# A change to a kernel

A Trainium2 kernel in Tile. Each change is traced through the code before it is run; then its result is given, and at the end why.

## The inputs

From the reference program:

~~~python
D_MODEL = 1024
BATCH = 1
SEQ = 512
DEPTH = 2
MLA_HEADS = 8
MLA_NOPE = 64
MLA_ROPE = 32
MLA_V = 64
MLA_Q_RANK = 256
MLA_KV_RANK = 128
ROPE_BASE = 10000.0
Q_BLOCK = 128
POS_MAX_OFFSET = 4096
MLSTM_HEADS = 4
MLSTM_DH = 64
MLSTM_CHUNK = 64
M_INIT = -1e30
SSD_HEADS = 4
SSD_HEADDIM = 64
SSD_GROUPS = 2
SSD_HPG = SSD_HEADS // SSD_GROUPS
SSD_STATE = 128
SSD_CONV = 5
SSD_CHUNK = 128
MLA_OUT = MLA_HEADS * MLA_V
MLSTM_W = MLSTM_HEADS * MLSTM_DH
SSD_INNER = SSD_HEADS * SSD_HEADDIM
MIX_WIDTH = MLA_OUT + MLSTM_W + SSD_INNER
SSD_CONV_DIM = SSD_INNER + 2 * SSD_GROUPS * SSD_STATE
IN_SIZES = (MLA_Q_RANK, MLA_KV_RANK, MLA_ROPE,
            MLSTM_W, MLSTM_W, MLSTM_W, MLSTM_W, 4 * MLSTM_HEADS,
            SSD_INNER, SSD_CONV_DIM, 2 * SSD_HEADS)
IN_WIDTH = sum(IN_SIZES)
N_GROUPS = 4
EXPERTS_PER_GROUP = 4
N_EXPERTS = N_GROUPS * EXPERTS_PER_GROUP
TOP_K = 2
D_EXPERT = 256
DEEPNORM_ALPHA = (2 * DEPTH) ** 0.25
DEEPNORM_BETA = (8 * DEPTH) ** -0.25
def setup_inputs(seed=0):
    out = dict(first_inputs(seed))
    for name, value in second_inputs(seed + 1).items():
        if name != "x":
            out[name + "_2"] = value
    return out
def setup_inputs(seed=0):
    import zlib
    import numpy as np
    out = dict(_drawn_inputs(seed))
    spreads = {}
    factors = {'mla_q_norm': 8.0,
     'mla_kv_norm': 8.0,
     'mlstm_norm': 6.533,
     'ssd_conv_b': 3.964,
     'ssd_d': 8.0,
     'ssd_norm': 4.462,
     'router_group_b': 5.733,
     'router_expert_b': 7.81}
    for name, (base, spread) in spreads.items():
        noise = np.random.default_rng([zlib.crc32(name.encode()), seed]).standard_normal(out[name].shape)
        drawn = base * np.exp(spread * noise) if base else spread * noise
        out[name] = __import__('jax').numpy.asarray(drawn.astype(out[name].dtype))
    for name, factor in factors.items():
        out[name] = (out[name] * factor).astype(out[name].dtype)
    return out
~~~

## The kernel

This version passes the check below. Parts that the changes do not touch are left out, as marked.

~~~python
import math
from contextlib import ExitStack
import numpy as np
import concourse.bass as bass
import concourse.tile as tile
from concourse import mybir
from concourse._compat import with_exitstack
from concourse.masks import make_identity
F32 = mybir.dt.float32
F16 = mybir.dt.float16
BF16 = mybir.dt.bfloat16
I32 = mybir.dt.int32
AF = mybir.ActivationFunctionType
ALU = mybir.AluOpType
AX = mybir.AxisListType
PSUM = bass.MemoryType.PSUM
DRAM = bass.MemoryType.DRAM
P = 128
T = 512
NT = 4
D = 1024
KD = 8
DEPTH = 2
AS = 16.0
NEG = -1.0e30
ALPHA = (2 * DEPTH) ** 0.25
NEXP = 16
CAP = 128
def pow2(fan_in):
    return float(2 ** round(math.log2(8.0 * math.sqrt(fan_in))))
WS_IN = pow2(1024)
WS_UQ = pow2(256)
WS_UKV = pow2(128)
# ... lines 34 to 39 stand in the diff
        self.tap = tap or (lambda *a: None)
        p = lambda name, bufs, **k: ctx.enter_context(self.pool(name, bufs, **k))
        self.cst = p("cst", 1)
        self.wst = p("wst", 2)
        self.wsp = p("wsp", 4)
        self.xtp = p("xtp", 1)
        self.sm = p("sm", 2)
        self.ps = p("ps", 1, space=PSUM)
        self.drg = p("drg", 1, space=DRAM)
        self.xT = self.xT_tiles(self.xtp, "xT")
        self.xn = "xn"
        self.consts()
    def pool(self, name, bufs=1, **k):
        return self.tc.tile_pool(name=name, bufs=bufs, reuse_waits="tile", **k)
    def acc(self, name="acc", tag=None):
        self.turn = not getattr(self, "turn", False)
        return self.ps.tile([P, 512], F32, tag=tag or ("acc" if self.turn else "acm"), name=name, bufs=2)
    def pss(self, name="pss"):
        return self.ps.tile([P, 512], F32, tag="s", name=name, bufs=2)
    def psx(self, name="psx"):
        return self.ps.tile([P, 512], F32, tag="acm", name=name, bufs=2)
    def pso(self, name="pso", dt=F32, n=512):
        return self.ps.tile([P, n], dt, tag="o", name=name, bufs=2)
    def consts(self):
# ... lines 64 to 71 left out
        nc.gpsimd.iota(rel, pattern=[[1, P]], base=0, channel_multiplier=-1,
# ... lines 73 to 81 left out
        sel = c.tile([8, 8], F16, name="sel0")
        nc.vector.tensor_scalar(sel, rel[:8, :8], 0.0, 256.0, op0=ALU.is_equal, op1=ALU.mult)
        self.sel = c.tile([8, 8, P], F16, name="sel")
        nc.vector.tensor_copy(self.sel, sel.unsqueeze(2).to_broadcast([8, 8, P]))
    def wstage(self, src, n, pool):
        st = pool.tile([P, 2048], F32, tag="wst", name="wst", bufs=2)
        self.nc.sync.dma_start(st[:, :n], src)
        return st
    def wsplit(self, st, n, scale, pool):
# ... lines 91 to 93 left out
        for a in range(0, n, 1024):
            b = min(n, a + 1024)
            nc.scalar.activation(wh[:, a:b], st[:, a:b], AF.Copy, scale=scale)
            nc.vector.scalar_tensor_tensor(wl[:, a:b], st[:, a:b], scale, wh[:, a:b],
                                           op0=ALU.mult, op1=ALU.subtract)
        return wh, wl
    def wload(self, src, n, scale):
        return self.wsplit(self.wstage(src, n, self.wst), n, scale, self.wsp)
    def split(self, hi, lo, src, scale=1.0):
        nc = self.nc
        self.last_act = nc.scalar.activation(hi, src, AF.Copy, scale=scale)
        nc.vector.scalar_tensor_tensor(lo, src, scale, hi, op0=ALU.mult, op1=ALU.subtract)
# ... lines 106 to 110 left out
    def rsqrt(self, name, a, n):
# ... lines 112 to 119 left out
        for _ in range(3):
# ... lines 121 to 127 left out
    def xT_tiles(self, pool, tag):
        return [pool.tile([P, KD, T], F16, tag=tag + i, name=tag + i) for i in "hl"]
    def xT_tile(self, src, t, dst, scale):
        nc = self.nc
        ts = slice(t * P, (t + 1) * P)
        for g in range(2):
            ps = self.pso("xT")
            for k in range(4):
                c = (4 * g + k) * P
                nc.tensor.transpose(ps[:, k * P:(k + 1) * P], src[:, c:c + P], self.idf)
            self.split(dst[0][:, 4 * g:4 * g + 4, ts], dst[1][:, 4 * g:4 * g + 4, ts],
                       ps.rearrange("p (k t) -> p k t", k=4), scale)
    def layernorm(self, x, src, u, g, b):
        nc = self.nc
        st = self.sm.tile([P, 2, 6], F32, name="ln_st")
        mv = self.sm.tile([P, 2], F32, name="ln_mv")
        for h in range(2):
            nc.vector.bn_stats(st[:, h, :], src[h])
        nc.vector.bn_aggr(mv, st.rearrange("p a b -> p (a b)"))
# ... lines 147 to 149 left out
        hs = [slice(h * 512, (h + 1) * 512) for h in range(2)]
        for h in range(2):
            nc.vector.scalar_tensor_tensor(x[:, hs[h]], src[h], mv[:, 0:1], g[:, hs[h]],
                                           op0=ALU.subtract, op1=ALU.mult)
        for h in range(2):
            nc.vector.scalar_tensor_tensor(x[:, hs[h]], x[:, hs[h]], rs, b[:, hs[h]], op0=ALU.mult, op1=ALU.add)
    def ln_rows(self, pool, ln, l, kind, u):
        g = self.load_row(pool, "lng", self.ap[ln + "_g"][l])
        b = self.load_row(pool, "lnb", self.ap[ln + "_b"][l])
        s = 1.0 if kind == "mix2" else AS
        if s * u != 1.0:
            self.nc.scalar.activation(g, g, AF.Copy, scale=s * u)
        if s != 1.0:
            self.nc.scalar.activation(b, b, AF.Copy, scale=s)
        return g, b
    def rms_x(self, pool, x, g):
        nc = self.nc
        xn = pool.tile([P, D], F32, tag=self.xn, name="xn", bufs=2)
        a = self.sm.tile([P, 1], F32, name="xn_a")
        nc.scalar.activation(xn, x, AF.Square, accum_out=a)
        nc.vector.tensor_scalar(a, a, 1.0 / D, 1e-6, op0=ALU.mult, op1=ALU.add)
# ... lines 171 to 173 left out
    def load_row(self, pool, name, ap, n=D):
        r = pool.tile([P, n], F32, tag=name, name=name)
        self.bcast_row(r, ap, n)
        return r
    def begin(self, kind, l):
        nx = {"kind": kind, "l": l}
        if kind != "out":
            nx["xT"] = self.xT
        if kind in ("moe", "mix2", "ffn2"):
# ... lines 183 to 188 stand in the diff
        if kind == "out":
            nc.sync.dma_start(self.out[0, t * P:(t + 1) * P, :], x)
            return
        if kind in ("mix2", "ffn2"):
            nc.scalar.dma_start(nx["res"][t * P:(t + 1) * P], x)
            self.xT_tile(self.rms_x(pool, x, g), t, nx["xT"], AS)
# ... lines 195 to 201 stand in the diff
                nc.scalar.activation(xa, x, AF.Copy, scale=ALPHA / AS)
            nc.gpsimd.tensor_tensor(xr[:, 1, :], x, xr[:, 0, :], op=ALU.subtract)
            nc.sync.dma_start(nx["rows"][t * P:(t + 1) * P, :], xr.rearrange("p a d -> p (a d)"))
            nc.sync.dma_start(nx["res"][t * P:(t + 1) * P], xa)
    def norm_gain(self, nx, pool):
        if nx["kind"] == "mix2":
            return self.load_row(pool, "ngain", self.ap["attn_g"][nx["l"]])
# ... lines 209 to 211 left out
    def mix_part(self, pool, k, src):
        ps = self.pso("mixT")
        for t in range(NT):
            self.nc.tensor.transpose(ps[:, t * P:(t + 1) * P], src[:, t, :], self.idf)
        self.split(self.mT[0][:, k, :], self.mT[1][:, k, :], ps, AS)
    def proj_out(self, l, key, cur, nx, ln=None):
        nc, tc = self.nc, self.tc
        with self.pool("po", 1) as po:
            m = self.mT
            g = self.norm_gain(nx, po)
            u = 1.0 / (AS * WS_IN)
            ws = WS_IN
            if ln is not None:
                u, ws = ALPHA * u, ws / ALPHA
                lg, lb = self.ln_rows(po, ln, l, nx["kind"], u)
            ch = [[self.wload(self.ap[key][l, h, k], 2048, ws) + (4,) for k in range(2)] for h in range(2)]
            for t in range(NT):
                x = po.tile([P, D], F32, tag="px", name="px", bufs=2)
                if ln is not None:
                    ps = [self.tm_gemm(m[0], m[1], ch[h], 512, t, "gO", res=(cur["xT"], h))
                          for h in range(2)]
                    self.layernorm(x, ps, u, lg, lb)
                else:
                    nc.scalar.dma_start(x, cur["res"][t * P:(t + 1) * P])
# ... lines 236 to 240 left out
    def bcast_row(self, dst, src_ap, n):
        self.nc.gpsimd.dma_start(dst, bass.AP(tensor=src_ap.tensor, offset=src_ap.offset,
                                              ap=[[0, dst.shape[0]], [1, n]]))
    def rope1_tables(self):
# ... lines 245 to 251 left out
        with self.pool("rp", 1) as rp:
            pi = rp.tile([P, T], I32, name="pi")
            pos = self.ap["positions"]
            nc.gpsimd.dma_start(pi, bass.AP(tensor=pos.tensor, offset=pos.offset, ap=[[0, P], [1, T]]))
# ... lines 256 to 275 left out
            ps = self.pso("tabk")
# ... lines 277 to 279 left out
    def params1(self, l):
        nc, c = self.nc, self.p1
        pr = {}
        for name, n in (("gq", 2), ("gkv", 1), ("cw", 6 * 6)):
# ... lines 284 to 289 left out
    def tm_gemm(self, xh, xl, chunks, n, t, name, tag=None, res=None):
        ps = self.acc(name, tag)
        parts = [(wh, wl, k) for wh, wl, ks in chunks for k in range(ks)]
        for i, (wh, wl, k) in enumerate(parts):
            self.mm3(ps[:, :n], xh[:, i, t * P:(t + 1) * P], xl[:, i, t * P:(t + 1) * P],
                     wh[:, k * n:(k + 1) * n], wl[:, k * n:(k + 1) * n], i == 0, i == len(parts) - 1)
            if i == 0 and res is not None:
                rows, h = res
                for j in range(4):
                    c = slice(j * P, (j + 1) * P)
# ... lines 300 to 303 left out
    def fm_gemm(self, xh, xl, chunks, n, c0, m, name, tag=None):
        ps = self.acc(name, tag)
        k0, last = 0, sum(c[2] for c in chunks) - 1
        for wh, wl, ks in chunks:
            for k in range(ks):
                kk = k0 + k
                self.mm3(ps[:m, :], wh[:, k * n + c0:k * n + c0 + m], wl[:, k * n + c0:k * n + c0 + m],
                         xh[:, kk, :], xl[:, kk, :], kk == 0, kk == last)
            k0 += ks
        return ps
    def block1(self, l, cur):
        with ExitStack() as es:
            with self.pool("p1") as self.p1:
# ... lines 317 to 322 stand in the diff
    def mixer1(self, l, cur):
        p1 = self.p1
        pr = self.params1(l)
        xh, xl = cur["xT"]
        self.mT = self.xT_tiles(p1, "mT")
        u = 1.0 / (AS * WS_IN)
        def load(key, i, n):
            return [self.wload(self.ap[key][l, i, h] if i is not None else self.ap[key][l, h],
                               4 * n, WS_IN) + (4,) for h in range(2)]
        r = lambda name: self.pool(name, side="right")
        cA = load("wA", None, 472)
        with self.pool("la") as la:
            with r("qa") as self.qa:
                with r("gp") as self.gp:
# ... lines 337 to 339 left out
                    for t in range(NT):
                        ps = self.tm_gemm(xh, xl, cA, 472, t, "gA", "acc")
                        self.nc.scalar.activation(pa[:, t, :], ps[:, :472], AF.Copy, scale=u)
# ... lines 343 to 350 left out
            with r("qm") as qm, r("m1") as m1:
                with r("s1") as self.q1, r("s2") as s2:
                    sd = self.ssd_tiles()
                    for b in (2, 4, 0, 3, 5, 1):
                        self.ssd_conv(b, pr, xh, xl, cC, cD, sd, u)
                    self.ssd_gate(xh, xl, cC, sd, u)
# ... lines 357 to 361 left out
                ml = self.mlstm_proj(qm, pr, xh, xl, cE, cB, u)
# ... lines 363 to 373 left out
    def gates1(self, l, pr, pa):
# ... lines 375 to 384 left out
        nc.scalar.activation(e, e, AF.Exp, scale=-1.0)
# ... lines 386 to 414 left out
        for nm, src in (("rowL", mt), ("rowI", mi)):
            ps = self.pso(nm)
            for t in range(NT):
                nc.tensor.transpose(ps[:, t * P:(t + 1) * P], src[:, t, :], self.idf)
            r = self.gp.tile([P, T], F32, tag="g3" if nm == "rowL" else "g4", name=nm)
            nc.scalar.activation(r, ps, AF.Copy)
            rows.append(r)
        L, I = rows
# ... lines 423 to 432 left out
        nc.vector.tensor_tensor(ub, I, cs_, op=ALU.subtract)
# ... lines 434 to 442 left out
        fr, br = slice(0, 32), slice(64, 96)
# ... lines 444 to 484 left out
        ps = self.pso("decb")
# ... lines 486 to 492 left out
        for i, src in enumerate((ub, we, mm_)):
# ... lines 494 to 502 left out
    def mla_latents(self, la, pr, pa, ss):
# ... lines 504 to 525 left out
        for j in range(4):
            ps = self.psx("cT")
            for t in range(NT):
                src = kr[:, t, :] if j == 3 else pa[:, t, j * P:(j + 1) * P]
# ... lines 530 to 537 left out
    def mla(self, p1, l, lat):
# ... lines 539 to 548 left out
        scale = 96.0 ** -0.5
        HG = 2
# ... lines 551 to 555 left out
        def project(g):
            mx = p2.tile([P, NT, HG], F32, name="mx")
# ... lines 558 to 595 left out
        ps = self.pso("mxT")
# ... lines 597 to 638 left out
    def pv(self, out, terms):
        mm = self.nc.tensor.matmul
        for i, (p, b, v) in enumerate(terms):
            bs, first, last = slice(b * P, (b + 1) * P), i == 0, i == len(terms) - 1
# ... lines 643 to 659 left out
    def ssd_conv(self, b, pr, xh, xl, cC, cD, sd, u):
        nc, p1, p2 = self.nc, self.q1, self.p2
        cw = pr["cw"].rearrange("p (b k) -> p b k", b=6)
# ... lines 663 to 676 left out
        nc.scalar.activation(th, y, AF.Tanh, scale=0.5)
# ... lines 678 to 712 left out
        ps = self.pss("diag")
# ... lines 714 to 719 left out
    def ssd_core(self, s2, m1, g, pr, sd, u):
# ... lines 721 to 724 left out
        xg = xs[:, :, gc].rearrange("p t (e d) -> p t e d", e=2)
# ... lines 726 to 744 left out
        st = s2.tile([P, NT, 2, P], F32, tag="sst", name="sst", bufs=2)
# ... lines 746 to 757 left out
        ps = self.blocks(B, C)
# ... lines 759 to 782 left out
        for half in range(2):
            ps, c = self.psx("ssI"), 0
            for t in (2 * half, 2 * half + 1):
                a, b = self.DST[t]
                n = (b - a) * P
                nc.tensor.matmul(ps[:, c:c + n], C[:, t * P:(t + 1) * P],
                                 st[:, t, a:b].rearrange("p d n -> p (d n)"), start=True, stop=True)
# ... lines 790 to 808 left out
    def mlstm_proj(self, p1, pr, xh, xl, cE, cB, u):
# ... lines 810 to 812 left out
        for i in range(4):
            ps = self.fm_gemm(xh, xl, cE, 512, i * P, P, "gE", "acc")
            x = p1.tile([P, T], F32, name="ml%d" % i)
            nc.scalar.activation(x, ps, AF.Copy, scale=u if i < 2 else u / 8.0)
            (q if i < 2 else k).append(x)
            if i >= 2:
                pt = self.psx("mkT")
                for t in range(NT):
                    nc.tensor.transpose(pt[:, t * P:(t + 1) * P], x[:, t * P:(t + 1) * P], self.idf)
                nc.scalar.activation(kt[:, i - 2], pt.rearrange("p (t f) -> p t f", t=NT), AF.Copy)
# ... lines 823 to 827 left out
        for t in range(NT):
            ps = self.tm_gemm(xh, xl, cB, 512, t, "gvo", "acc")
            nc.scalar.activation(v[:, t, :, 0:64], ps[:, 0:256].rearrange("p (h d) -> p h d", h=4), AF.Copy, scale=u)
# ... lines 831 to 833 left out
    def mlstm_head(self, p1, h, mo, q, k, kt, v, og):
        nc, p2 = self.nc, self.p2
        i, r = h // 2, slice(64 * (h % 2), 64 * (h % 2) + 64)
        if h % 2 == 0:
# ... lines 838 to 841 left out
            for d_ in range(2):
                ts = slice(P * (1 - d_), P * (4 - d_))
# ... lines 844 to 846 left out
        for d_ in range(2):
            t3 = slice(d_, d_ + 3)
            nc.vector.tensor_tensor(vw[:, t3, d_], v[:, t3, h],
                                    self.wec[:, t3, 2 * d_, h:h + 1].to_broadcast([P, 3, 66]), op=ALU.mult)
        ps, c, U = self.psx("mlU"), 0, {}
# ... lines 852 to 859 left out
        for d_ in range(2):
            ts = (1, 2, 3) if d_ == 0 else (2, 1, 0)
            step = 1 if d_ == 0 else -1
            nc.scalar.activation(self.mst[r, ts[0], d_], U[ts[0] - step, d_], AF.Copy)
# ... lines 864 to 868 left out
        ps = self.blocks(k[i][r], q[i][r])
        for d_ in range(2):
            e = dk[:, d_].rearrange("p c i -> p (c i)")
            nc.vector.tensor_tensor(e, ps, e, op=ALU.mult)
            o = self.pso("lo")
            for t in range(NT):
                inter = self.DST[t][0] <= d_ < self.DST[t][1]
                c = slice(t * 66, t * 66 + 65)
# ... lines 877 to 886 left out
            if d_ == 0:
                hs = mo[:, :, 64 * (h % 2):64 * (h % 2) + 64]
                nc.vector.tensor_tensor(hs, o3[:, :, :64], den.to_broadcast([P, NT, 64]), op=ALU.mult)
            else:
                tmp = p2.tile([P, NT, 64], F32, tag="ltmp", name="ltmp", bufs=1)
                nc.vector.tensor_tensor(tmp, o3[:, :, :64], den.to_broadcast([P, NT, 64]), op=ALU.mult)
                nc.vector.tensor_tensor(hs, hs, tmp, op=ALU.add)
    def mlstm_norm(self, i, mo, og):
# ... lines 895 to 898 left out
        nc.vector.tensor_reduce(mu, m4, axis=AX.X, op=ALU.add)
# ... lines 900 to 907 left out
        rs = self.rsqrt("ml_rs", va, 2 * NT).rearrange("p (t e) -> p t e", t=NT)
        nc.vector.tensor_tensor(m4, m4, rs.unsqueeze(3).to_broadcast([P, NT, 2, 64]), op=ALU.mult)
        nc.vector.tensor_tensor(mo, mo, og[:, :, P * i:P * i + P], op=ALU.mult)
    def moe_consts(self):
        nc, c = self.nc, self.c1
        self.tri = c.tile([P, P], F16, name="tri")
# ... lines 914 to 921 stand in the diff
                       allow_small_or_imprecise_dtypes=True)
        self.rev4 = c.tile([P, 4], F32, name="rev4")
        nc.gpsimd.iota(self.rev4, pattern=[[-1, 4]], base=4, channel_multiplier=0,
                       allow_small_or_imprecise_dtypes=True)
    def first_max(self, mp, v, name):
        nc = self.nc
        n = v.shape[2]
        m = mp.tile([P, NT, n, 1], F32, name=name + "m")
        oh = mp.tile([P, NT, n, 4], F32, name=name + "o")
        k = mp.tile([P, NT, n, 1], F32, name=name + "k")
        fl = lambda x: x.rearrange("p t n e -> p (t n) e")
        rev = self.rev4.unsqueeze(1).to_broadcast([P, NT * n, 4])
        nc.vector.tensor_reduce(m, v, axis=AX.X, op=ALU.max)
        nc.vector.tensor_tensor(oh, v, m.to_broadcast([P, NT, n, 4]), op=ALU.is_equal)
        nc.vector.tensor_tensor(fl(oh), fl(oh), rev, op=ALU.mult)
        nc.vector.tensor_reduce(k, oh, axis=AX.X, op=ALU.max)
        nc.vector.tensor_tensor(fl(oh), fl(oh), fl(k).to_broadcast([P, NT * n, 4]), op=ALU.is_equal)
        return oh, m
    def moe(self, l, cur):
        nc, tc = self.nc, self.tc
        with ExitStack() as es:
            mp = es.enter_context(self.pool("mp", 1))
            m2 = es.enter_context(self.pool("m2", 2))
            xh, xl = cur["xT"]
            xr_d = cur["rows"]
            wr = mp.tile([P, KD, 20], F32, name="wr")
            nc.gpsimd.dma_start(wr, self.ap["w_r"][l])
            wrh = mp.tile([P, KD, 20], F16, name="wrh")
            wrl = mp.tile([P, KD, 20], F16, name="wrl")
            self.split(wrh, wrl, wr, WS_IN)
            rb = mp.tile([P, 20], F32, name="rb")
            self.bcast_row(rb, self.ap["r_b"][l], 20)
            ps = self.pss("rlog")
            for t in range(NT):
                for k in range(KD):
                    self.mm3(ps[:, 20 * t:20 * t + 20], xh[:, k, t * P:(t + 1) * P], xl[:, k, t * P:(t + 1) * P],
                             wrh[:, k], wrl[:, k], k == 0, k == KD - 1)
            lg = mp.tile([P, NT, 20], F32, name="lg")
            nc.vector.scalar_tensor_tensor(lg, ps[:, :80].rearrange("p (t e) -> p t e", t=NT),
                                           1.0 / (AS * WS_IN), rb.unsqueeze(1).to_broadcast([P, NT, 20]),
                                           op0=ALU.mult, op1=ALU.add)
            lg5 = lg.rearrange("p t (g e) -> p t g e", g=5)
            oh5, m5 = self.first_max(mp, lg5, "r1")
            oh, gm = oh5[:, :, 0], m5[:, :, 0]
            s2 = mp.tile([P, NT, 4, 4], F32, name="s2")
# ... lines 967 to 969 left out
            o2, m2_ = self.first_max(mp, s2, "r2")
            msk = mp.tile([P, NT, NEXP], F32, name="msk")
            cmb = mp.tile([P, NT, NEXP], F32, name="cmb")
            mskh = mp.tile([P, NT, NEXP], F16, name="mskh")
# ... lines 974 to 978 left out
            ge = mp.tile([P, NT, 4], F32, name="gexp")
            nc.vector.tensor_tensor(ge, lg[:, :, 0:4], gm.to_broadcast([P, NT, 4]), op=ALU.subtract)
            nc.scalar.activation(ge, ge, AF.Exp)
            gp = mp.tile([P, NT, 1], F32, name="gp")
            nc.vector.tensor_reduce(gp, ge, axis=AX.X, op=ALU.add)
            nc.vector.reciprocal(gp, gp)
            w2 = mp.tile([P, NT, 4, 1], F32, name="w2")
            w1 = mp.tile([P, NT, 4, 1], F32, name="w1")
# ... lines 987 to 996 left out
            ps = self.pso("pos")
            for t in range(NT):
                for t2 in range(t + 1):
                    nc.tensor.matmul(ps[:, NEXP * t:NEXP * (t + 1)], self.tri if t2 == t else self.ones_h,
                                     mskh[:, t2], start=t2 == 0, stop=t2 == t)
            pos = mp.tile([P, NT, NEXP], F32, name="pos")
            nc.vector.tensor_copy(pos, ps[:, :NT * NEXP].rearrange("p (t e) -> p t e", t=NT))
            inb = mp.tile([P, NT, NEXP], F32, name="inb")
            nc.vector.scalar_tensor_tensor(inb, pos, float(CAP), msk, op0=ALU.is_lt, op1=ALU.mult)
            ovf = mp.tile([P, NT, NEXP], F32, name="ovf")
            nc.vector.tensor_tensor(ovf, msk, inb, op=ALU.subtract)
# ... lines 1008 to 1013 stand in the diff
            cr = mp.tile([P, NT, NEXP], F32, name="cr")
            nc.vector.tensor_scalar(cr, cmb, 4096.0, None, op0=ALU.mult)
            for i in range(1, 4):
                nc.vector.tensor_copy(V[:, :, :, i], cr)
                if i < 3:
                    nc.vector.tensor_tensor(cr, cr, V[:, :, :, i], op=ALU.subtract)
            us = 1.0 / (AS * WS_IN)
            oc = mp.tile([P, 1], F32, name="oc")
            nc.vector.tensor_reduce(oc, ovf, axis=AX.XY, op=ALU.add)
            och = mp.tile([P, 1], F16, name="och")
            nc.vector.tensor_copy(och, oc)
            ps = self.pso("ovc")
            nc.tensor.matmul(ps[:1, :1], och, self.ones_h[:, :1], start=True, stop=True)
            oi = mp.tile([1, 1], I32, name="oi")
            nc.vector.tensor_copy(oi, ps[:1, :1])
            cov = mp.tile([P, NEXP, NT], F32, name="cov")
# ... lines 1030 to 1032 left out
            st, ws = [], []
            def keep(c):
                if c % 10 >= 2 * self.EW and c < 40:
                    return self.wsp
                return self.ew[c % 10 // self.EW % 2]
            def stage(n):
                while len(st) < min(n, 3 * NEXP):
# ... lines 1040 to 1077 stand in the diff
                for i in range(2):
                    pt = self.pso("xgT", F16, 1024)
                    for k in range(KD):
                        nc.tensor.transpose(pt[:, k * P:(k + 1) * P], xg[:, i * D + k * P:i * D + (k + 1) * P],
                                            self.idh)
                    s = m2.tile([P, KD, P], F16, tag="xgt%d" % i, name="xgt%d" % i)
# ... lines 1084 to 1107 stand in the diff
                nps = front(e + 1, xt[e + 1]) if e + 1 < NEXP else None
# ... lines 1109 to 1122 stand in the diff
            return nx
    def expert_in(self, gu, xk):
        ps = self.acc("gu", "acc")
        for k in range(KD):
            hi, lo = xk(k)
            if k % 4 == 0:
                wh, wl = gu(k // 4)
            s = slice((k % 4) * 512, (k % 4 + 1) * 512)
            self.mm3(ps, hi, lo, wh[:, s], wl[:, s], k == 0, k == KD - 1)
        return ps
    def expert_out(self, m2, ps, dn, c, put):
        nc = self.nc
        us = 1.0 / (AS * WS_IN)
        th = m2.tile([P, 256], F32, tag="eth", name="eth")
        nc.scalar.activation(th, ps[:, :256], AF.Tanh, scale=0.5 * us)
        nc.vector.scalar_tensor_tensor(th, th, 1.0, ps[:, :256], op0=ALU.add, op1=ALU.mult)
        nc.vector.scalar_tensor_tensor(th, th, c, ps[:, 256:], op0=ALU.mult, op1=ALU.mult)
        pt = self.pss("hT")
        for k in range(2):
            nc.tensor.transpose(pt[:, k * P:(k + 1) * P], th[:, k * P:(k + 1) * P], self.idf)
        hh = m2.tile([P, 2, P], F16, tag="ehh", name="ehh")
        hl = m2.tile([P, 2, P], F16, tag="ehl", name="ehl")
        self.split(hh, hl, pt[:, :256].rearrange("p (k t) -> p k t", k=2), AS)
        dn = dn()
        for n in range(2):
            py = self.acc("ey", "acm")
            for k in range(2):
                s = slice(k * 1024 + n * 512, k * 1024 + (n + 1) * 512)
                self.mm3(py, hh[:, k], hl[:, k], dn[0][:, s], dn[1][:, s], k == 0, k == 1)
            put(n, py)
    def overflow(self, l, mp, m2, oi, cov, xh, xl, cur):
        nc, tc = self.nc, self.tc
        n = nc.values_load(oi[:1, :1], min_val=0, max_val=2 * T)
# ... lines 1156 to 1162 stand in the diff
                        self.split(w[0][:, h], w[1][:, h], st, scale)
                    return w
                for t in range(NT):
                    c = m2.tile([P, 1], F32, tag="ovc", name="ovc")
                    nc.vector.tensor_copy(c, cov[:, bass.ds(e, 1), t])
                    x = m2.tile([P, D], F32, tag="mx", name="mx")
                    nc.scalar.dma_start(x, cur["res"][t * P:(t + 1) * P])
                    def put(h, ps):
                        xs = x[:, h * 512:(h + 1) * 512]
                        nc.vector.scalar_tensor_tensor(xs, ps, 1.0 / (AS * WS_DN), xs, op0=ALU.mult, op1=ALU.add)
                    ps = self.expert_in(lambda i: load(self.ap["w_gu"][l, e, i], WS_IN),
                                        lambda k: (xh[:, k, t * P:(t + 1) * P], xl[:, k, t * P:(t + 1) * P]))
                    self.expert_out(m2, ps, lambda: load(self.ap["w_dn"][l, e], WS_DN), c, put)
                    nc.scalar.dma_start(cur["res"][t * P:(t + 1) * P], x)
    def rope2_tables(self):
        c = self.cst
        self.cs2 = c.tile([P, NT, 2, 32], F32, name="cs2")
        self.nc.sync.dma_start(self.cs2, self.ap["c_rope2"])
    def mixer2(self, l, cur):
        nc, tc = self.nc, self.tc
        with ExitStack() as es:
            b0 = es.enter_context(self.pool("b0", 1))
            self.mT = self.xT_tiles(b0, "mT")
            with self.pool("p2", 2) as self.p2, self.pool("b1", 1) as self.b1:
                self.ptp, self.npt = self.p2, (9, 2)
                self.mix2(l, cur)
            nx = self.begin("ffn2", l)
            self.proj_out(l, "w_out_2", cur, nx)
            return nx
    def mix2(self, l, cur):
        nc, b1 = self.nc, self.b1
        xh, xl = cur["xT"]
        u = 1.0 / (AS * WS_IN)
# ... lines 1196 to 1218 left out
        def values(ch, nh, tag, h0):
            v = self.values(b1, tag, nh, 512 // nh, h0, nh)
            for t in range(NT):
                self.put_values(v, t, self.tm_gemm(xh, xl, ch, 512, t, "gV2", "acc"), u)
            return v
        ti = table(3)
        iq = self.qk_heads(xh, xl, load(0), ti, False, True, u)
        wi = [self.wload(self.ap["w2i"][l], KD * 72, WS_IN) + (8,)]
        iw = b1.tile([P, NT, 8], F32, name="iw")
        ik = self.idx_key(xh, xl, wi, ti, u, iw)
        sc = self.idx_scores(iq, ik, iw)
        v = values(load(3), 8, "vv", 4)
        qk_m = self.qk_heads(xh, xl, load(2), table(0), True, False, u)
        td = table(1)
        qk_0 = self.qk_heads(xh, xl, load(4), td, True, False, u)
# ... lines 1234 to 1237 left out
        def dput(h, ot):
            i, m = divmod(h, 2)
            for half, o in enumerate(ot):
# ... lines 1241 to 1267 left out
        qk_1 = self.qk_heads(xh, xl, load(5), td, True, False, u)
        diff(0, qk_0)
        qk_s = self.qk_heads(xh, xl, load(1), table(2), True, False, u)
# ... lines 1271 to 1280 left out
    def diff_lambda(self, l):
# ... lines 1282 to 1290 left out
        nc.vector.tensor_reduce(s, pr, axis=AX.X, op=ALU.add)
# ... lines 1292 to 1318 left out
    def qk_heads(self, xh, xl, ch, tab, norm, all_q, u):
        nc, p2 = self.nc, self.p2
        ra = p2.tile([P, 2, NT, 4, 64], F32, tag="ra", name="ra", bufs=2)
        st = p2.tile([P, 2, NT, 4, 128], F16, tag="qst", name="qst", bufs=1)
        ss = self.sm.tile([P, 2, NT, 4], F32, tag="qkss", name="qkss")
        for t in range(NT):
            ps = self.tm_gemm(xh, xl, ch, 512, t, "gqk", "acc")
            self.rope(ra[:, :, t], ps, tab, t, 2, 4)
            if norm:
                sq = p2.tile([P, 512], F32, tag="rsq", name="rsq")
                nc.scalar.activation(sq, ps, AF.Square, scale=u)
                nc.vector.tensor_reduce(ss[:, :, t], sq.rearrange("p (a h d) -> p a h d", a=2, h=4),
                                        axis=AX.X, op=ALU.add)
# ... lines 1332 to 1337 left out
        for a in range(2):
# ... lines 1339 to 1353 left out
            else:
                sl = p2.tile([P, NT, 4, 64], F16, tag="lst", name="lst", bufs=1)
# ... lines 1356 to 1366 left out
    def idx_key(self, xh, xl, ch, tab, u, iw):
        nc, p2 = self.nc, self.p2
        st = p2.tile([P, NT, 2, 128], F16, tag="lst", name="ist", bufs=1)
# ... lines 1370 to 1417 left out
    def attend(self, qk, nh, v, vs, mask, put):
        nc, p2 = self.nc, self.p2
        q, kd, kl = qk
        scale = 64 ** -0.5
        mx = p2.tile([P, NT, nh], F32, tag="mx2", name="mx2")
# ... lines 1423 to 1458 left out
    def ffn2(self, l, cur):
        nc, tc = self.nc, self.tc
        with ExitStack() as es:
# ... lines 1462 to 1465 left out
            xh, xl = cur["xT"]
# ... lines 1467 to 1490 left out
            for n in range(2):
# ... lines 1492 to 1498 left out
                ws = [load(c) for c in range(3, 6)]
                for t in range(NT):
                    for c in range(3, 6):
                        mm(ps[t], ws[c - 3], 4 * c, 4 if c < 5 else 2, t)
                    xt = xs[t][:, n * 512:(n + 1) * 512]
# ... lines 1504 to 1532 left out
def prepare(inp):
# ... lines 1534 to 1559 left out
    cw=[]
# ... lines 1561 to 1568 left out
    def wo(w): return np.stack([np.stack([kmaj(w[l][:,h*512:(h+1)*512],8) for h in range(2)]) for l in range(DEPTH)])
# ... lines 1570 to 1574 left out
    gu=np.concatenate([i["expert_w_gate"],i["expert_w_up"]],3)
# ... lines 1576 to 1610 left out
~~~

## The check

Each version is built for the chip and then run in the instruction-level simulator with its race detector on. The run must end, and the outputs must be finite and agree with the reference within bounds. A version can fail by a data race, a semaphore race, a deadlock, NaN or inf, wrong values, a read of memory that it has not written, or a refusal by the build. The simulator fills memory that was never written with NaN and refuses most reads of bytes that still belong to an earlier tile. Tile gives a tile its slot at its first write; tiles of one tag take their slots in the order in which the code first writes them, while other ready work may be reordered; a deadlock over slots is found when the kernel is built.

## Change 1, to the kernel above

~~~diff
--- before.py
+++ after.py
@@ -34,6 +34,7 @@
 WS_DN = pow2(256)
 WS_FD = pow2(2816)
 class Kern:
+    NL = 2
     EW = 3
     def __init__(self, ctx, tc, ap, out, tap=None):
         self.ctx, self.tc, self.nc, self.ap, self.out = ctx, tc, tc.nc, ap, out
@@ -183,6 +184,7 @@
             nx["res"] = self.drg.tile([T, D], F32, name="res", bufs=2)
         if kind == "moe":
             nx["rows"] = self.drg.tile([T, 2 * D], F16, name="rows", bufs=2)
+            nx["xrow"] = []
         return nx
     def finish(self, nx, pool, t, x, g=None, scale=1.0):
         nc, kind = self.nc, nx["kind"]
@@ -195,7 +197,8 @@
             return
         self.xT_tile(x, t, nx["xT"], scale)
         if kind == "moe":
-            xr = pool.tile([P, 2, D], F16, tag="xrow", name="xrow", bufs=2)
+            xr = self.xg.tile([P, 2, D], F16, tag="xg", name="xrow")
+            nx["xrow"].append(xr)
             xa = pool.tile([P, D], F32, tag="xa", name="xa", bufs=2)
             with self.tc.issue_after(self.last_act.ins):
                 nc.scalar.activation(xr[:, 0, :], x, AF.Copy)
@@ -317,6 +320,7 @@
                 with self.pool("p2", 2) as self.p2, self.pool("dr", 1, space=DRAM) as self.dr:
                     self.mixer1(l, cur)
                 self.ew = [es.enter_context(self.pool("ew%d" % i, self.EW, side="right")) for i in range(2)]
+                self.xg = es.enter_context(self.pool("xg", 4, side="right"))
                 nx = self.begin("moe", l)
                 self.proj_out(l, "w_out", cur, nx, "ln1")
             return self.moe(l, nx)
@@ -914,8 +918,8 @@
         nc.vector.tensor_scalar(self.tri, self.m_gt, 0.0, None, op0=ALU.is_lt)
         self.ones_h = c.tile([P, P], F16, name="ones_h")
         nc.vector.memset(self.ones_h, 1.0)
-        self.iota_h = c.tile([P, P], F16, name="iota_h")
-        nc.gpsimd.iota(self.iota_h, pattern=[[1, P]], base=0, channel_multiplier=0,
+        self.iota_h = c.tile([P, T], F16, name="iota_h")
+        nc.gpsimd.iota(self.iota_h, pattern=[[1, T]], base=0, channel_multiplier=0,
                        allow_small_or_imprecise_dtypes=True)
         self.tok = c.tile([P, NT], F32, name="tok")
         nc.gpsimd.iota(self.tok, pattern=[[P, NT]], base=0, channel_multiplier=1,
@@ -1008,6 +1012,28 @@
             posm = mp.tile([P, NT, NEXP], F32, name="posm")
             nc.vector.scalar_tensor_tensor(posm, pos, 1.0, inb, op0=ALU.add, op1=ALU.mult)
             nc.vector.tensor_scalar(posm, posm, -1.0, None, op0=ALU.add)
+            def onehots(e0):
+                ohs = m2.tile([P, NT, 2, P], F16, tag="ohs", name="ohs")
+                for e in range(2):
+                    for t in range(NT):
+                        nc.vector.tensor_scalar(ohs[:, t, e], self.iota_h[:, :P], posm[:, t, e0 + e:e0 + e + 1], None,
+                                                op0=ALU.is_equal)
+                return ohs
+            def select(ohs, e):
+                xt = [m2.tile([P, KD, P], F16, tag="xgt%d" % i, name="xgt%d" % i) for i in range(2)]
+                for h in range(2):
+                    for i in range(2):
+                        ps = (self.pso, self.psx)[i]("sel")
+                        for k in range(4):
+                            c = (4 * h + k) * P
+                            for t in range(NT):
+                                nc.tensor.matmul(ps[:, k * P:(k + 1) * P], cur["xrow"][t][:, i, c:c + P], ohs[:, t, e],
+                                                 start=t == 0, stop=t == NT - 1)
+                        (nc.scalar.copy, nc.vector.tensor_copy)[i](xt[i][:, 4 * h:4 * h + 4],
+                                                                   ps.rearrange("p (k t) -> p k t", k=4))
+                return xt
+            ohs = onehots(0)
+            xt = [select(ohs, 0)]
             V = mp.tile([P, NT, NEXP, 5], F16, name="V")
             nc.gpsimd.memset(V[:, :, :, 4], 1.0)
             nc.vector.tensor_copy(V[:, :, :, 0], self.tok.unsqueeze(2).to_broadcast([P, NT, NEXP]))
@@ -1040,38 +1066,48 @@
                     c = len(st)
                     e, i = divmod(c, 3)
                     src = self.ap["w_gu"][l, e, i] if i < 2 else self.ap["w_dn"][l, e]
-                    st.append(self.wstage(src, 2048, self.wst if c in (6, 7) or c >= 10 and c % 2 else self.ew[0]))
+                    i = c - 10
+                    if i >= 0 and i % 6 < 2:
+                        s = self.xtp.tile([P, 2048], F32, tag=("xTh", "xTl")[i % 6], name="wst")
+                        nc.sync.dma_start(s, src)
+                        st.append(s)
+                    else:
+                        st.append(self.wstage(src, 2048, self.wst if c in (6, 7) or i >= 0 and i % 6 in (2, 3) else self.ew[0]))
             def fetch(n):
                 while len(ws) < min(n, 3 * NEXP):
                     c = len(ws)
                     stage(c + 1)
                     ws.append(self.wsplit(st[c], 2048, WS_IN if c % 3 < 2 else WS_DN, keep(c)))
+            def front(e, xt):
+                fetch(3 * e + 3)
+                return self.expert_in(lambda i: ws[3 * e + i], lambda k: (xt[0][:, k], xt[1][:, k]))
             fetch(2 * self.EW)
             stage(10)
+            ps = front(0, xt[0])
+            xt.append(select(ohs, 1))
             self.overflow(l, mp, m2, oi, cov, xh, xl, cur)
+            stage(12)
             sidx = mp.tile([P, 2, NEXP], I32, name="sidx")
             cw = mp.tile([P, NEXP], F32, name="cwt")
-            def slots(e0, g):
-                eg = slice(e0, e0 + g)
+            row = mp.tile([P, NEXP], F32, name="row")
+            def slots(e0, ohs):
+                eg = slice(e0, e0 + 2)
                 ps = self.pss("slots")
-                ohs = m2.tile([P, NT, g, P], F16, tag="ohs", name="ohs")
-                for e in range(g):
-                    for t in range(NT):
-                        nc.vector.tensor_scalar(ohs[:, t, e], self.iota_h, posm[:, t, e0 + e:e0 + e + 1], None,
-                                                op0=ALU.is_equal)
+                for e in range(2):
                     for t in range(NT):
                         nc.tensor.matmul(ps[:, 5 * e:5 * e + 5], ohs[:, t, e], V[:, t, e0 + e],
                                          start=t == 0, stop=t == 3)
                 sl = m2.tile([P, 2, 5], F32, tag="sl", name="sl")
-                nc.vector.tensor_copy(sl[:, :g], ps[:, :5 * g].rearrange("p (e c) -> p e c", e=g))
-                nc.vector.tensor_copy(sidx[:, 0, eg], sl[:, :g, 0])
-                nc.vector.tensor_scalar(sl[:, :g, 4], sl[:, :g, 4], -1024.0, 1024.0, op0=ALU.mult, op1=ALU.add)
-                nc.vector.tensor_tensor(sidx[:, 1, eg], sl[:, :g, 4], sl[:, :g, 0], op=ALU.add)
-                nc.vector.tensor_tensor(cw[:, eg], sl[:, :g, 3], sl[:, :g, 2], op=ALU.add)
-                nc.vector.tensor_tensor(cw[:, eg], cw[:, eg], sl[:, :g, 1], op=ALU.add)
+                nc.vector.tensor_copy(sl, ps[:, :10].rearrange("p (e c) -> p e c", e=2))
+                nc.vector.tensor_copy(sidx[:, 0, eg], sl[:, :, 0])
+                nc.vector.tensor_scalar(sl[:, :, 4], sl[:, :, 4], -1024.0, 1024.0, op0=ALU.mult, op1=ALU.add)
+                nc.vector.tensor_tensor(row[:, eg], sl[:, :, 4], sl[:, :, 0], op=ALU.add)
+                nc.vector.tensor_copy(sidx[:, 1, eg], row[:, eg])
+                nc.vector.tensor_tensor(cw[:, eg], sl[:, :, 3], sl[:, :, 2], op=ALU.add)
+                nc.vector.tensor_tensor(cw[:, eg], cw[:, eg], sl[:, :, 1], op=ALU.add)
                 return nc.vector.tensor_scalar(cw[:, eg], cw[:, eg], 0.5 * us * us / 4096.0, None, op0=ALU.mult)
             def tokens(e):
-                xg = m2.tile([P, 2 * D], F16, tag="xg", name="xg", bufs=3)
+                xg = self.xg.tile([P, 2 * D], F16, tag="xg", name="xg")
                 nc.gpsimd.indirect_dma_start(out=xg, out_offset=None, in_=xr_d,
                                              in_offset=bass.IndirectOffsetOnAxis(ap=sidx[:, 0, e:e + 1], axis=0))
                 xt = []
@@ -1084,24 +1120,29 @@
                     nc.scalar.copy(s, pt.rearrange("p (k t) -> p k t", k=KD))
                     xt.append(s)
                 return xt
-            def front(e, xt):
-                fetch(3 * e + 3)
-                return self.expert_in(lambda i: ws[3 * e + i], lambda k: (xt[0][:, k], xt[1][:, k]))
             def back(e, ps):
-                yt = m2.tile([P, D], F32, tag="yt", name="yt")
+                if e < NEXP - self.NL:
+                    yt = m2.tile([P, D], F32, tag="yt", name="yt")
+                    def put(n, py):
+                        nc.scalar.activation(yt[:, n * 512:(n + 1) * 512], py, AF.Copy, scale=1.0 / (AS * WS_DN))
+                    self.expert_out(m2, ps, lambda: ws[3 * e + 2], cw[:, e:e + 1], put)
+                    nc.gpsimd.indirect_dma_start(out=cur["res"], in_=yt, in_offset=None,
+                                                 out_offset=bass.IndirectOffsetOnAxis(ap=sidx[:, 1, e:e + 1], axis=0),
+                                                 bounds_check=T - 1, oob_is_err=False, compute_op=ALU.add)
+                    return
+                y = self.ew[0].tile([P, 2, D], F16, tag="wst", name="y", bufs=2)
+                oht = m2.tile([P, 2 * T], F16, tag="ohs", name="oht")[:, :T]
+                nc.vector.tensor_scalar(oht, self.iota_h, row[:, e:e + 1], None, op0=ALU.is_equal)
                 def put(n, py):
-                    nc.scalar.activation(yt[:, n * 512:(n + 1) * 512], py, AF.Copy, scale=1.0 / (AS * WS_DN))
+                    s = slice(n * 512, (n + 1) * 512)
+                    self.split(y[:, 0, s], y[:, 1, s], py, 1.0 / WS_DN)
                 self.expert_out(m2, ps, lambda: ws[3 * e + 2], cw[:, e:e + 1], put)
-                nc.gpsimd.indirect_dma_start(out=cur["res"], in_=yt, in_offset=None,
-                                             out_offset=bass.IndirectOffsetOnAxis(ap=sidx[:, 1, e:e + 1], axis=0),
-                                             bounds_check=T - 1, oob_is_err=False, compute_op=ALU.add)
-            slots(0, 1)
-            last = slots(1, 1)
-            xt = [tokens(0), tokens(1)]
+                ys.append((oht, y))
+            last = slots(0, ohs)
             with tc.issue_after(last.ins):
                 fetch(10)
-            ps = front(0, xt[0])
-            slots(2, 2)
+            slots(2, onehots(2))
+            ys, mx = [], []
             for e in range(NEXP):
                 if e + 2 < NEXP:
                     xt.append(tokens(e + 2))
@@ -1109,14 +1150,26 @@
                 back(e, ps)
                 ps = nps
                 if e % 2 == 0 and e + 4 < NEXP:
-                    slots(e + 4, 2)
+                    slots(e + 4, onehots(e + 4))
+                if e == NEXP - self.NL - 1:
+                    for t in range(NT):
+                        x = self.xg.tile([P, D], F32, tag="xg", name="mx")
+                        nc.sync.dma_start(x, cur["res"][t * P:(t + 1) * P])
+                        mx.append(x)
+            self.xT = self.xT_tiles(self.xtp, "xT")
             nx = self.begin("mix1", l + 1) if l + 1 < DEPTH else self.begin("mix2", 0)
             gain = self.norm_gain(nx, mp)
             self.xn = "yt"
             g, b = self.ln_rows(mp, "ln2", l, nx["kind"], 1.0)
-            for t in range(NT):
-                x = m2.tile([P, D], F32, tag="mx", name="mx")
-                nc.scalar.dma_start(x, cur["res"][t * P:(t + 1) * P])
+            for t, x in enumerate(mx):
+                for h in range(2):
+                    hs = slice(h * 512, (h + 1) * 512)
+                    ps = self.acc("ysum")
+                    for i, (oht, y) in enumerate(ys):
+                        for j in range(2):
+                            nc.tensor.matmul(ps, oht[:, t * P:(t + 1) * P], y[:, j, hs],
+                                             start=i + j == 0, stop=i == self.NL - 1 and j == 1)
+                    nc.vector.scalar_tensor_tensor(x[:, hs], ps, 1.0 / AS, x[:, hs], op0=ALU.mult, op1=ALU.add)
                 self.layernorm(x, [x[:, :512], x[:, 512:]], 1.0, g, b)
                 self.finish(nx, m2, t, x, gain)
             self.xn = "xn"
@@ -1156,7 +1209,7 @@
         with tc.If(n > 0):
             with tc.For_i(0, NEXP, 1) as e:
                 def load(src, scale):
-                    w = [m2.tile([P, 2048], F16, tag="xg", name="wo", bufs=3) for _ in range(2)]
+                    w = [self.xg.tile([P, 2048], F16, tag="xg", name="wo") for _ in range(2)]
                     for h in (slice(0, D), slice(D, 2 * D)):
                         st = m2.tile([P, D], F32, tag="yt", name="wos")
                         nc.sync.dma_start(st, src[:, h])
~~~

### Trace

1. Hunks in order.
- `NL = 2` is added.
- `begin("moe")` gains the list `xrow`.
- `finish` takes `xr` from `self.xg` tag "xg" instead of a two-buffer "xrow".
- `block1` opens pool `xg`, 4 buffers, right side.
- `iota_h` widens from 128 to 512 columns.
- `onehots` and `select` are new, and experts 0 and 1 use them.
- `stage` places some weights under xtp tags "xTh"/"xTl".
- `front(0)` and the second `select` run before `overflow`, and `stage(12)` after it.
- `slots` takes its one-hots as an argument and keeps `row`.
- `tokens` draws from `self.xg`.
- `back` has a second path for the last two experts (`y` in ew[0] "wst", `oht` in "ohs").
- The residual is loaded into `mx` at e == 13, `self.xT` is made anew, and the tail adds the sum over `ys`.
- The overflow weights use `self.xg`.

2. Pool "xg". `xr` is [P,2,D] F16, 2*1024*2 = 4096 bytes. The token tile, the overflow `w` and `mx` ([P,D] F32) are also 4096. First writes: four `xr` (t = 0..3) fill all 4 slots. Does anything want a slot while they live? The last readers are the matmuls of `select(ohs, 1)`, which stand before `self.overflow`. Inside overflow, `load` makes two tiles per call: two for gu(0), two for gu(1), then two for dn, each released by its own matmuls; 4 slots suffice. `tokens(2)` at e = 0 comes later still. Closed by that order.

3. `select`. `xrow[t][:, i, c:c+P]` is [token, feature] and `ohs[:, t, e]` is [token, slot], so `lhsT.T @ rhs` gives [feature, slot]: for h = 0, k = 0, c = 0; for h = 1, k = 3, c = 896. It fills `xt[i][:, 4h:4h+4]`, the layout `front` reads as `xt[0][:, k]`. Do four groups in one bank spoil each other through `start`? Per the Trainium skill's PSUM page, a first matmul clears bits over the whole bank, not data; each slice finishes its t = 0..3 before the next begins, so no open sum loses its bits. Outputs are 512 fp32, one bank. The evacuations are ScalarE and VectorE reads of PSUM into F16 SBUF, which is legal. Unfilled slots give zeros; `posm` is -1 for tokens not in the expert, outside 0..127.

4. One-hot tiles. `ohs` is 4*2*128*2 = 2048 bytes, 2 slots. `onehots(0)` lives until `slots(0, ohs)` after overflow. `onehots(2)` takes the second slot; `onehots(4)` at e = 0 takes the first, and so on to `onehots(14)` at e = 10. Then `oht` for 14 and 15 needs 1024*2 = 2048 bytes each and holds both slots to the end. No later request exists. `V` is written before `slots(0, ohs)` is called, though after the first `select`, which does not read it.

5. Does `front(0)` before overflow starve "acc"? The tag has 2 slots. The held `ps` takes one; overflow's `expert_in` takes the other, read to the end by `expert_out` each t before the next. `ey` uses "acm", hT uses "s", two each, none held. `xt[0]` and `xt[1]` occupy both "xgt" slots; `tokens(2)` reuses the first after `front(0)`. Enough slots everywhere.

6. Staging. c = 0..9 go as before (6, 7 to wst). c = 10: i = 0, "xTh"; c = 11: "xTl"; 12, 13 wst; 14, 15 ew[0]; c = 46: i = 36, "xTh"; 47: "xTl". The source address is taken before `i` is reassigned. Tile size: 2048*4 = 8192 bytes against KD*T*2 = 8192. Could a stage overwrite `xh` while overflow reads it? `stage(10)` stops at c = 9, and c = 10, 11 are first written by `stage(12)`, after overflow; Tile waits for the old tile's readers. At the end `self.xT_tiles` makes fresh tiles whose first writers, `finish`, follow all 48 splits. `begin` then picks up the new `self.xT`. Closed.

7. `y` in ew[0] "wst". Size 2*1024*2 = 4096, within an 8192 slot. Back(14) runs after `front(15)`, whose `fetch(48)` has staged and split everything; the last ew[0] stages are c = 44, 45. So both slots are free for y(14) and y(15). For the weight slots, c = 46 and 47 go to ew[0], taking the slots of c = 40 (read by front(13)) and c = 41 (read by back(13)); both precede front(15). No cycle.

8. `mx`. At e == 13 `back(13)` has issued the last scatter, since 14 and 15 take the other path. `tokens(15)` was written earlier in that trip. Four `mx` tiles follow in the 4 slots, each after a token tile's transposes. The sync DMA reads `cur["res"]` after accumulating gpsimd DMAs; by the Trainium skill's DMA page not even one shared queue orders a read after an earlier DMA's write, so a semaphore is needed, and Tile derives it from the shared tile `cur["res"]`. Stages 45..47 may queue behind it on sync; scatter 13 needs only back(13), not expert 15.

9. Values. `row` = 1024 - 1024*count + token: a filled slot gives its token 0..511, an empty one 1024, which matches nothing in `iota_h` (0..511, exact in F16). `oht[:, t*P:...]` is [slot, token], and the product with `y` is [token, d]. WS_DN = 2^7; `split` with 1/WS_DN leaves 16*y as hi plus lo, and the tail multiplies by 1/AS. `start` holds only at i = j = 0 and `stop` at i = 1, j = 1. Each 512-column half is one bank. `cw` zero makes empty rows zero. `onehots` slices `iota_h[:, :P]`, matching slot numbers.

10. Names. `ys, mx` are bound before the loop calls `back`; `row` is bound before `slots`; `select`, `slots` and `tokens` use local `ps`/`xt`, so the outer `ps` of front(0) survives until back(0). `sidx[:, 1]` is converted from integral `row`.

11. Space. In proj_out: +16384 for xg, -8192 for xrow, +768 for iota_h. In moe: +16384 - 12288 + 768 + 64 = about 4.9 KB. Several constant and parameter tiles are left out, so the total cannot be formed. The visible large pieces in moe (wst 16K, wsp 32K, xtp 16K, ew 64K, xg 16K, m2 about 32K, mp about 18K) come to about 194K, leaving some room below 208K.

12. Forecast. No access was found unordered or unwritten. The riskiest new one is staging weights over xTh/xTl, closed by `stage(12)` standing after `overflow`; next is the early `mx` load, closed by the DRAM tile dependency. The remaining doubt is unseen SBUF space in proj_out. The version should pass.

Verdict before the run: it passes the check (chance of passing: 82 in 100).

### Result

The version deadlocked.

~~~text
DeadlockException: Deadlock detected!
Tile wst_4268 (needed by I-4269, InstDMACopy from kernel.py::1072) is waiting for a slot of tag 'xTh' of pool 'xtp' (bufs=1); all of that tag's slots are held by xTh_75.
Tile wst_4270 (needed by I-4271, InstDMACopy from kernel.py::1072) is waiting for a slot of tag 'xTl' of pool 'xtp' (bufs=1); all of that tag's slots are held by xTl_76.
Tile wst_4682 (needed by I-4683, InstDMACopy from kernel.py::89) is waiting for a slot of tag 'wst' (without tag= or offset=, a tile's tag is its name) of pool 'wst' (bufs=2); all of that tag's slots are held by wst_3786, wst_3788.
Tile wst_4698 (needed by I-4699, InstDMACopy from kernel.py::89) is waiting for a slot of tag 'wst' (without tag= or offset=, a tile's tag is its name) of pool 'ew0' (bufs=2); all of that tag's slots are held by wst_3790, wst_3792.
Tile ohs_4426 (needed by I-4427, InstTensorScalarPtr from kernel.py::1019) is waiting for a slot of tag 'ohs' (without tag= or offset=, a tile's tag is its name) of pool 'm2' (bufs=2); all of that tag's slots are held by ohs_3634, ohs_4317.
Tile gu_3924 (needed by I-3907, BassTileConditionalBlock from kernel.py::1209) is waiting for a slot of tag 'acc' of pool 'ps' (bufs=2); only 1 of that tag's slots is held (by gu_3794), but this control-flow block can't start until as many are free as its body uses.
If the tiles on a line above must be live at the same time, raise bufs= for their tag or give some of them another tag.
  line 1660, in kernel: with tile.TileContext(nc) as tc:
~~~

## Trying a fix

The decisive line is that of gu_3924: the control-flow block of `overflow` cannot start until as many slots of "acc" are free as its body uses. One of two is held, by gu_3794. The change's `ps = front(0, xt[0])` before `self.overflow` makes gu_3794, and its last reader is `back(0, ps)`, behind the block. Inside, four trips over t call `expert_in`, whose `self.acc("gu", "acc")` takes both slots in turn. Block and back(0) thus wait for each other. The xTh, xTl, wst, ew0 and ohs lines concern later work held up behind it. The body needs a tag with two free slots. Tag "o" has them: the `select`, `pos` and `ovc` tiles are copied out before the block. Moving `front(0)` would undo the change's early start. The body's other printed tags hold nothing across it.

~~~diff
--- before.py
+++ after.py
@@ -1175,6 +1175,6 @@
             self.xn = "xn"
             return nx
-    def expert_in(self, gu, xk):
-        ps = self.acc("gu", "acc")
+    def expert_in(self, gu, xk, tag="acc"):
+        ps = self.acc("gu", tag)
         for k in range(KD):
             hi, lo = xk(k)
@@ -1225,5 +1225,5 @@
                         nc.vector.scalar_tensor_tensor(xs, ps, 1.0 / (AS * WS_DN), xs, op0=ALU.mult, op1=ALU.add)
                     ps = self.expert_in(lambda i: load(self.ap["w_gu"][l, e, i], WS_IN),
-                                        lambda k: (xh[:, k, t * P:(t + 1) * P], xl[:, k, t * P:(t + 1) * P]))
+                                        lambda k: (xh[:, k, t * P:(t + 1) * P], xl[:, k, t * P:(t + 1) * P]), "o")
                     self.expert_out(m2, ps, lambda: load(self.ap["w_dn"][l, e], WS_DN), c, put)
                     nc.scalar.dma_start(cur["res"][t * P:(t + 1) * P], x)
~~~

The block no longer asks for "acc", so gu_3794 may stay until back(0). Its two "o" slots are free once `select(ohs, 1)` and the `ovc` count have been read, and `tokens(2)` takes them only later. The tile is still 2048 bytes per partition with two buffers, so PSUM does not grow. The remaining risk is another fault behind this one, such as a tag requirement of the block that the message did not list, or numeric trouble in the new tail. Chance of passing: 83 in 100.

The patched version passed the check.

The run confirms that the build now orders every instruction and the outputs agree with the reference; the patched version was not run on a chip. The patch cures the fault for the check: the block asks for no "acc" slot, and `front(0)` keeps its early place. It gives up little: the block now needs both "o" slots free, so it waits for the last "sel" and "ovc" reads. Placing `front(0)` after `self.overflow(...)` is another place to mend, untried.

## Why change 1 failed

The rule that decides the case comes from the message: where a tag's held slots belong to tiles that a control-flow block does not use, the block starts only once its whole slot demand for that tag is free. Two slots are needed, and 2 − 1 = 1 is free.

`back(0)` cannot go first. Its reads of gu_3794 write `th`, of tag "eth", and the last of them takes `cw`, which comes from `slots(0, ohs)` through a PSUM tile of tag "s". Overflow's body uses both tags earlier in the code, and tiles of one tag are first written in code order. The message does not name the edge that holds `back(0)`; either of these would.

In the passing kernel overflow ran before `front(0, xt[0])`, so no "acc" tile was held.

On a chip. The build stops while the instructions are being ordered, so no program exists and nothing reaches a chip.

The trace in hindsight. Step 5 went wrong. It asked the right question, "Does `front(0)` before overflow starve "acc"?", and found the held slot, but closed with "overflow's `expert_in` takes the other, read to the end by `expert_out` each t before the next".

That assumes the body may begin with one free slot and reuse it trip by trip, as straight-line code could. The printed code shows `tc.If(n > 0)` around `tc.For_i`, with four unrolled calls of a two-slot tag inside. A conditional block is scheduled as one unit, so the demand has to be counted for the whole body, before it starts.

Step 6 closed the xTh and xTl reuse by code order after overflow. That order holds, but only if overflow can start. The patched version left both the early `front(0)` and the staging as the change wrote them and passed.

To carry over. When a change moves a tile's first write ahead of a `tc.If` or loop block that does not use the tile and its last read stays behind it, count every slot of that tag the whole body uses and check that this many remain free beside the held one.
